# A change to a kernel

A Trainium2 kernel in raw Bass. Each change is traced through the code before it is run; then its result is given, and at the end why.

## The inputs

From the reference program:

~~~python
D_MODEL = 2048
BATCH = 1
SEQ = 256
DEPTH = 2
CHUNK = 64
N_META = 16
Q_BLOCK = 128
N_MIXERS = 4
NORM_EPS = 1e-6
LN_EPS = 1e-5
SWA_HEADS = 32
SWA_KV_HEADS = 8
SWA_GROUP = SWA_HEADS // SWA_KV_HEADS
SWA_HEAD_DIM = D_MODEL // SWA_HEADS
SWA_WINDOW = 128
SWA_WINDOW_CHUNKS = SWA_WINDOW // CHUNK
DIFF_HEAD_DIM = 128
DIFF_HEADS = D_MODEL // (2 * DIFF_HEAD_DIM)
CONV_WIDTH = 31
MLA_HEADS = 16
MLA_Q_RANK = 512
MLA_KV_RANK = 512
MLA_NOPE_DIM = 128
MLA_ROPE_DIM = 64
MLA_V_DIM = 128
ROPE_THETA = 10000.0
D_FF = 4 * D_MODEL
N_SWA_LAYERS = (DEPTH + N_MIXERS - 1) // N_MIXERS
N_DIFF_LAYERS = (DEPTH + N_MIXERS - 2) // N_MIXERS
N_CONV_LAYERS = (DEPTH + N_MIXERS - 3) // N_MIXERS
N_MLA_LAYERS = (DEPTH + N_MIXERS - 4) // N_MIXERS
kernel_name = "hybrid_chunk_causal_interleaved_trunk"
~~~

The reference program's inputs, by name, type and shape:

~~~text
x: float32 [1, 256, 2048]
meta_tokens: float32 [16, 2048]
mix_pre_g: float32 [2, 2048]
mix_post_g: float32 [2, 2048]
ffn_pre_g: float32 [2, 2048]
ffn_post_g: float32 [2, 2048]
swa_w_in: float32 [1, 2048, 3072]
swa_sinks: float32 [1, 32]
swa_w_out: float32 [1, 2048, 2048]
diff_w_in: float32 [1, 2048, 6144]
diff_lam_q1: float32 [1, 128]
diff_lam_k1: float32 [1, 128]
diff_lam_q2: float32 [1, 128]
diff_lam_k2: float32 [1, 128]
diff_subln_g: float32 [1, 256]
diff_w_out: float32 [1, 2048, 2048]
conv_w_pw1: float32 [0, 2048, 4096]
conv_b_pw1: float32 [0, 4096]
conv_w_dw: float32 [0, 31, 2048]
conv_b_dw: float32 [0, 2048]
conv_ln_g: float32 [0, 2048]
conv_ln_b: float32 [0, 2048]
conv_w_pw2: float32 [0, 2048, 2048]
conv_b_pw2: float32 [0, 2048]
mla_w_in: float32 [0, 2048, 1088]
mla_q_norm_g: float32 [0, 512]
mla_kv_norm_g: float32 [0, 512]
mla_w_uq: float32 [0, 512, 3072]
mla_w_ukv: float32 [0, 512, 4096]
mla_w_out: float32 [0, 2048, 2048]
ffn_w1: float32 [2, 2048, 8192]
ffn_w2: float32 [2, 8192, 2048]
~~~

## The kernel

This version passes the check below. Parts that the changes do not touch are left out, as marked.

~~~python
from contextlib import ExitStack, contextmanager
import math
import numpy as np
import concourse.bass as bass
from concourse import mybir
from concourse.alu_op_type import AluOpType as ALU
F32 = mybir.dt.float32
F32R = mybir.dt.float32r
ACT = mybir.ActivationFunctionType
AX = mybir.AxisListType
P = 128
D = 2048
SEQ = 256
META = 16
L = META + SEQ
KC = D // P
# ... lines 17 to 19 left out
CHUNK = 64
NQ = SEQ // CHUNK
# ... lines 22 to 30 left out
SWA_WIN = 2 * CHUNK
SWA_KEYS = META + SWA_WIN
DIFF_HEADS = 8
PANEL = D // GW
BLOCKS = D_FF // D
G_SWA = 0
G_SWA_Q = G_SWA + KV_GROUPS
G_WOUT0 = G_SWA_Q + PANEL
G_FFN0 = G_WOUT0 + PANEL
G_DIFF = G_FFN0 + 2 * PANEL * BLOCKS
G_WOUT1 = G_DIFF + 3 * DIFF_HEADS
G_FFN1 = G_WOUT1 + PANEL
GROUPS = G_FFN1 + 2 * PANEL * BLOCKS
LAMBDA_INIT = 0.8 - 0.6 * math.exp(-0.3)
GAIN_LOADS = 4
SMALL_LOADS = 4 + 1 + 1
MIX_PRE, MIX_POST, FFN_PRE, FFN_POST = range(4)
ATT0, ATT1, AUX, STAT = 4, 5, 6, 7
SWA_N = [META + CHUNK] + [SWA_KEYS] * 3
SWA_OFF = [0, 80, 224, 368]
DIFF_N = [META + CHUNK * (c + 1) for c in range(NQ)]
DIFF_BANK = [ATT0, ATT1, ATT1, ATT0]
DIFF_OFF = [0, 0, DIFF_N[1], DIFF_N[0]]
DIFF_PAD = [META + P, META + P, META + 2 * P, META + 2 * P]
DIFF_AT = [0, 144, 288, 560]
DIFF_P = 832
H_BLOCKS = [(0, 1), (1, 2)] + [(c, c + 2) for c in range(2, KC, 2)]
Y_STEPS = PANEL + 1
BY_CHUNK = [(g, s) for s in range(UNITS) for g in range(2)]
# ... lines 60 to 66 stand in the diff
    def __init__(self, eng, sem):
        self.eng, self.sem, self.value, self.marks = eng, sem, 0, 0
    def mark(self, instruction):
        instruction.then_inc(self.sem, 1)
        self.value = self.value + 1
        self.marks += 1
    def wait(self):
        self.eng.wait_ge(self.sem, self.value)
    @contextmanager
    def turns(self, i, count, per):
        before, marks = self.value, self.marks
        self.value = before + i * per
        yield
        assert self.marks - marks == per, (self.marks - marks, per)
        self.value, self.marks = before + count * per, marks + count * per
def trunk(nc, a, out):
    ctx = ExitStack()
    with ctx:
        def sb(name, shape, dt=F32):
            return ctx.enter_context(nc.sbuf_tensor(name, shape, dt))
        def sem(name):
            return ctx.enter_context(nc.semaphore(name))
        ps = ctx.enter_context(nc.psum_tensor("ps", [P, 8, 512], F32))
        raw = sb("raw", [P, UNITS, UK, GW])
        w_hi = sb("w_hi", [P, UNITS, UK, GW], F32R)
        w_lo = sb("w_lo", [P, UNITS, UK, GW], F32R)
        h = sb("h", [P, KC, L])
        x_hi = sb("x_hi", [P, KC, L], F32R)
        x_lo = sb("x_lo", [P, KC, L], F32R)
# ... lines 96 to 108 left out
        fold = sb("fold", [P, CHUNK])
# ... lines 110 to 114 left out
        lam_exp = sb("lam_exp", [P, 2])
        map_sign = sb("map_sign", [P, 1])
# ... lines 117 to 154 left out
        coef = sb("coef", [P, NQ, CHUNK])
# ... lines 156 to 163 left out
        def swa_o(t, e):
            return ps[0:SWA_DH, ATT0 + t, :].rearrange("p (c e r) -> p c e r", c=NQ, e=2)[:, :, e, :]
        def swa_z(z, e, tile):
            return z[CHUNK * e:CHUNK * (e + 1), tile, META:L].rearrange("p o (c r) -> p (o c) r", c=NQ)
        def meta_o(e):
            return ps[0:SWA_DH, STAT, 2 * P:3 * P].rearrange("p (g e t r) -> p g e t r", g=2, e=2, t=2)[:, :, e, :, :]
        def meta_z(z, e, tiles):
            return z[CHUNK * e:CHUNK * (e + 1), tiles, 0:META].rearrange("p (g t) r -> p g t r", g=2)
# ... lines 172 to 190 left out
        cols_done = sem("cols_done")
        sinks_ready = sem("sinks_ready")
        cols_ready = sem("cols_ready")
        lam_ready = sem("lam_ready")
# ... lines 195 to 198 left out
        h_sq_ready = sem("h_sq_ready")
# ... lines 200 to 217 left out
        v_ready = sem("v_ready")
# ... lines 219 to 263 left out
        A = slice(0, L)
        @block.sync
        def _(sp):
# ... lines 267 to 274 left out
            def load_two(G, srcs, order):
                for i, (g, s) in enumerate(order):
                    if G == G_SWA and i == UNITS:
# ... lines 278 to 292 left out
            load_two(G_SWA, [swa_cols(D), swa_cols(D + GW)], BY_CHUNK)
            load(G_SWA + 2, swa_cols(D + 2 * GW))
            load(G_SWA + 3, swa_cols(D + 3 * GW))
# ... lines 296 to 330 left out
        def _(pool):
# ... lines 332 to 338 left out
            pool.affine_select(out=fold[:, :], in_=fold[:, :], compare_op=ALU.not_equal, fill=1.0,
                               base=0, pattern=[[-1, CHUNK]], channel_multiplier=1).then_inc(consts, 1)
            pool.wait_ge(consts, 5)
            pool.affine_select(out=fold[:, :], in_=fold[:, :], compare_op=ALU.not_equal, fill=1.0,
                               base=-CHUNK, pattern=[[-1, CHUNK]], channel_multiplier=1).then_inc(consts, 1)
            pool.memset(q[:, :], 0.0).then_inc(zeroed, 1)
            pool.memset(q_meta[:, :], 0.0).then_inc(zeroed, 1)
            pool.memset(p_win[:, :, 0, META + CHUNK:], 0.0).then_inc(zeroed, 1)
            pool.memset(p_keys[:, :, :, :], 0.0).then_inc(zeroed, 1)
            pool.memset(pt_mq[:, :], 0.0).then_inc(zeroed, 1)
            def h_sum(B):
                pool.wait_ge(h_sq_ready, KC * B + 2)
                pool.tensor_tensor(pre_sum[:, :], y[:, 0, :], y[:, 1, :], ALU.add).then_inc(summed, 1)
                for c in range(2, KC):
                    pool.wait_ge(h_sq_ready, KC * B + c + 1)
                    pool.wait_ge(summed, (KC - 1) * B + c - 1)
                    pool.tensor_tensor(pre_sum[:, :], pre_sum[:, :], y[:, c, :], ALU.add).then_inc(summed, 1)
                pool.wait_ge(summed, (KC - 1) * (B + 1))
# ... lines 357 to 378 left out
        def _(pe):
# ... lines 380 to 407 left out
            def group(G, parity, hi, lo, tok, ready=None, at=None):
                for s in range(UNITS):
                    unit(UNITS * G + s, s, G, s, parity, hi, lo, tok, ready)
                    for work in (at or {}).get(s, ()):
                        work()
# ... lines 413 to 417 left out
            def x_chunk(B):
                return lambda c: pe.wait_ge(x_ready, KC * B + c + 1)
            def pre_stat_sum(B, n=L):
                pe.wait_ge(pre_sum_ready, B + 1)
# ... lines 422 to 430 left out
                    src = sq if ended else sq_sum
                    last = pe.matmul(ps[:, STAT, 0:n], ones[:, :], src[:, m, tok], start=(m == 0 and not ended),
                                     stop=(m == GT - 1 and ended))
                if ended:
                    last.then_inc(post_stat, 1)
            pe.wait_ge(consts, 6)
            pe.wait_ge(gains_in, 16 * GAIN_LOADS)
            pe.transpose(ps[:, 0, 0:P], gain_rows[:, :], ident[:, :]).then_inc(cols_done, 1)
            def x_turn(chunks):
                for c in chunks:
                    half, c_half = c // (KC // 2), c % (KC // 2)
                    if c_half == 0:
                        pe.wait_ge(rows_in[half], 16 * 3)
                    if c >= 4:
                        pe.wait_ge(h_ready, c - 3)
                    b = 4 + c % 4
                    pe.transpose(ps[:, b, 0:META], meta_rows[half][:, P * c_half:P * (c_half + 1)],
                                 ident[0:META, 0:META])
                    for r in range(2):
                        last = pe.transpose(ps[:, b, META + P * r:META + P * (r + 1)],
                                            rows[:, r, P * c:P * (c + 1)], ident[:, :])
                    last.then_inc(turned, 1)
            def lambda_turn():
                pe.wait_ge(small_in, 16 * SMALL_LOADS)
                pe.wait_ge(h_ready, KC)
                pe.transpose(ps[:, ATT1, 0:6], lam_rows[:, :], ident[0:6, 0:6]).then_inc(cols_done, 1)
            def lambda_sums():
# ... lines 458 to 464 stand in the diff
                for w in range(3):
                    t0 = META + CHUNK * w
                    pe.transpose(ps[:, ATT0 + j, P * w:P * (w + 1)], src[:, t0:t0 + P], ident[:, :])
                last = pe.transpose(ps[:, ATT0 + j, 3 * P:4 * P], v_first[:, P * j:P * (j + 1)], ident[:, :])
                last.then_inc(v_turned, 1)
            def swa_scores(j, g):
                pe.wait_ge(q_ready, 2 * j + g + 1)
                n = 4 * j + 2 * g
                if not isinstance(n, int) or n > 0:
                    pe.wait_ge(o_ready, n)
                k0 = (2 * j + g) * L
                for t in range(2):
                    for c in range(NQ):
                        qc = q[:, P * (NQ * t + c):P * (NQ * t + c + 1)]
                        keys = [(0, SWA_N[c])] if c < 2 else [(0, META), (META + CHUNK * (c - 1), SWA_WIN)]
                        col = SWA_OFF[c]
                        for at, nk in keys:
                            last = pe.matmul(ps[:, ATT0 + t, col:col + nk], qc, k_all[:, bass.ds(k0 + at, nk)],
                                             start=True, stop=True)
                            col += nk
                    last.then_inc(s_done, 1)
            def meta_scores(j):
                for g in range(2):
                    last = pe.matmul(ps[:, STAT, META * g:META * (g + 1)], q_meta[:, :],
                                     k_all[:, bass.ds((2 * j + g) * L, META)], start=True, stop=True)
                last.then_inc(ms_done, 1)
            def swa_turn(n):
                for t in range(2):
                    pe.wait_ge(pn_ready, n + t + 1)
                    for c in range(NQ):
                        last = pe.transpose(ps[:, ATT0 + t, P * c:P * (c + 1)], p_win[:, t, c, META:], ident[:, :])
# ... lines 496 to 500 left out
            def swa_values(j, g):
# ... lines 502 to 504 left out
                for t in range(2):
                    pe.wait_ge(pt_win_ready, n + t + 1)
                    pe.sem_inc(begun, 1)
                    for c in range(NQ):
                        cols = slice(P * c, P * (c + 1))
                        o = ps[0:SWA_DH, ATT0 + t, cols]
                        dv = slice(SWA_DH * g, SWA_DH * (g + 1))
                        pe.matmul(o, vz[:, c, dv], pt_keys[:, t, :],
                                  start=True, stop=False)
                        win = slice(P * max(c - 1, 0) + SWA_DH * g, P * max(c - 1, 0) + SWA_DH * (g + 1))
                        last = pe.matmul(o, vw[:, win], pt_win[:, t, cols], start=False, stop=True)
                    last.then_inc(pv_done, 1)
            def meta_turn(j):
                pe.wait_ge(mpn_ready, j + 1)
                pe.transpose(ps[0:META, STAT, P:2 * P], p_meta[:, :], ident[:, :]).then_inc(mpt_done, 1)
            def meta_values(j):
                pe.wait_ge(mpt_ready, j + 1)
                pe.sem_inc(begun, 1)
                for g in range(2):
                    last = pe.matmul(ps[0:SWA_DH, STAT, 2 * P + CHUNK * g:2 * P + CHUNK * (g + 1)],
                                     vz[:, 0, SWA_DH * g:SWA_DH * (g + 1)],
                                     pt_mq[:, CHUNK * g:CHUNK * (g + 1)], start=True, stop=True)
                last.then_inc(mpv_done, 1)
            def first(j):
                return {0: [lambda: swa_scores(j, 0)], 2: [lambda: swa_turn(4 * j)],
                        3: [lambda: swa_values(j, 0)]}
            def second(j):
                return {0: [lambda: swa_scores(j, 1), lambda: meta_scores(j)],
# ... lines 533 to 542 stand in the diff
            with pe.Fori(1, SWA_PAIRS) as j:
                group(G_SWA_Q + 2 * j, 0, x_hi, x_lo, A, at=second(j - 1))
                group(G_SWA_Q + 2 * j + 1, 1, x_hi, x_lo, A, at=first(j))
            def panel(G, hi, lo, tok, ready=None, order=None, at=None):
                if order:
                    two_groups(G, order, hi, lo, tok, ready, at)
                else:
                    group(G, 0, hi, lo, tok, ready)
                    group(G + 1, 1, hi, lo, tok)
                with pe.Fori(1, PANEL // 2 - 1) as i:
                    group(G + 2 * i, 0, hi, lo, tok)
                    group(G + 2 * i + 1, 1, hi, lo, tok)
                group(G + PANEL - 2, 0, hi, lo, tok)
            def mlp(G, layer, tok, B, p):
                n = tok.stop - tok.start
                def z_chunk(b):
                    z0 = PANEL * (BLOCKS * layer + b)
                    return lambda c: pe.wait_ge(z_ready, z0 + c // GT + 1) if c % GT == 0 else None
                def blocks(b, ready=None, order=None, at=None):
                    G1 = G + 2 * PANEL * b
                    panel(G1, x_hi, x_lo, tok, ready, order, at)
                    group(G1 + PANEL - 1, 1, x_hi, x_lo, tok)
                    panel(G1 + PANEL, z_hi, z_lo, tok, z_chunk(b))
                blocks(0, x_chunk(B), BY_CHUNK, {6: [lambda: pre_stat_sum(B, n)]})
                group(G + 2 * PANEL - 1, 1, z_hi, z_lo, tok)
                with pe.Fori(1, BLOCKS - 1) as b:
                    blocks(b)
                    group(G + 2 * PANEL * b + 2 * PANEL - 1, 1, z_hi, z_lo, tok)
# ... lines 571 to 582 left out
            panel(G_WOUT0, z_hi, z_lo, A, z_parts, LATE_LAST, at)
            last_group(G_WOUT0 + PANEL - 1, A, 0)
            mlp(G_FFN0, 0, A, 1, 1)
# ... lines 586 to 594 left out
            def diff_scores(hd):
                pe.wait_ge(dq_ready, hd + 1)
                for m in range(2):
                    half = slice(CHUNK * m, CHUNK * (m + 1))
                    for c in range(NQ):
                        last = pe.matmul(ps[half, DIFF_BANK[c], DIFF_OFF[c]:DIFF_OFF[c] + DIFF_N[c]],
                                         dq[:, m, CHUNK * c:CHUNK * (c + 1)],
                                         k[:, m, 0:DIFF_N[c]], start=True, stop=True)
                last.then_inc(ds_done, 1)
            def diff_turn(hd):
                pe.wait_ge(coef_ready, hd + 1)
                for c in range(NQ):
                    cols = slice(CHUNK * c, CHUNK * (c + 1))
# ... lines 608 to 610 left out
                    last = pe.matmul(ps[0:META, ATT0, cols], p_diff[:, at:at + META], coef[:, c, :],
                                     start=True, stop=True)
                    if c >= 2:
                        last = pe.matmul(ps[:, ATT0, GW + CHUNK * (c - 2):GW + CHUNK * (c - 1)],
# ... lines 615 to 617 left out
            def diff_values(hd):
# ... lines 619 to 621 left out
                for f in range(2):
# ... lines 623 to 626 left out
                    last = pe.matmul(ps[:, STAT, SEQ * f + 2 * CHUNK:SEQ * (f + 1)], v[:, 1, cols],
                                     pt_win[:, 1, 0:2 * CHUNK], start=False, stop=True)
                last.then_inc(dpv_done, 1)
            def diff_stat(hd):
                pe.wait_ge(o_sq_ready, hd + 1)
                for f in range(2):
                    last = pe.matmul(ps[:, ATT0, 0:SEQ], ones[:, :], o_sq[:, f, :], start=(f == 0), stop=(f == 1))
                last.then_inc(o_stat, 1)
            pe.wait_ge(pads_zeroed, 2)
            two_groups(G_DIFF, BY_CHUNK, x_hi, x_lo, A, x_chunk(2), {6: [lambda: pre_stat_sum(2)]})
            first = lambda hd: {0: [lambda: diff_scores(hd)], 2: [lambda: diff_turn(hd)], 3: [lambda: diff_values(hd)]}
            second = lambda hd: {0: [lambda: diff_stat(hd)]}
            def head(hd, o, at=None):
                G = G_DIFF + 2 + 3 * hd
                group(G, o, x_hi, x_lo, X, at=at)
                group(G + 1, 1 - o, x_hi, x_lo, A, at=first(hd))
                group(G + 2, o, x_hi, x_lo, A, at={**second(hd), 1: [lambda: dv_turn(hd + 1)]})
# ... lines 644 to 648 left out
            group(G_DIFF + 2 + 3 * hd, 1, x_hi, x_lo, X)
# ... lines 650 to 658 left out
                if n >= 4:
                    pe.wait_ge(out_ready, n - 3)
                for i in range(4):
                    last = pe.transpose(ps[:, n % 4, P * i:P * (i + 1)],
                                        h[:, 4 * c4 + i, META + P * r:META + P * (r + 1)], ident[:, :])
                last.then_inc(out_turned, 1)
        @block.scalar
        def _(act):
            own = Tally(act, sca)
            def split_hi(G, s):
                act.wait_ge(landed[s], 16 * (G + 1))
                if not isinstance(G, int) or G > 0:
                    act.wait_ge(units_used, UNITS * (G - 1) + s + 1)
                act.activation(w_hi[:, s], raw[:, s], ACT.Copy).then_inc(hi_ready, 1)
            def slot(G, at=None, following=UNITS):
                for s in range(UNITS):
                    if s < following:
                        split_hi(G + 1, s)
                    for work in (at or {}).get(s, ()):
                        work()
            def two_slots(G, at):
                slot(G, at)
                slot(G + 1, {i - UNITS: work for i, work in at.items()})
            def x_split(B, c, gain):
                act.wait_ge(h_ready, KC * B + c + 1)
                act.activation(x_hi[:, c, :], h[:, c, :], ACT.Copy,
                               scale=gains[:, gain + c:gain + c + 1]).then_inc(x_hi_ready, 1)
# ... lines 686 to 698 stand in the diff
                               scale=1.0 / D).then_inc(pre_std, 1)
            eps_norm = eps[:, 0:1]
            eps_ln = eps[:, 1:2]
            for i, name in enumerate(("mix_pre_g", "mix_post_g", "ffn_pre_g", "ffn_post_g")):
                act.dma_start(gain_rows[2 * KC * i:2 * KC * (i + 1), :],
                              a[name].rearrange("l (c p) -> (l c) p", p=P)).then_inc(gains_in, 16)
            act.wait_ge(eps_ready, 3)
            use_table(ACT.Sqrt)
            act.wait_ge(cols_ready, 1)
            operand(0, G_SWA, column(MIX_PRE, 0, 0))
            def swa_exp(n):
                for t in range(2):
                    act.wait_ge(neg_ready, n + t + 1)
                    for c in range(NQ):
                        act.activation(p_win[:, t, c, 0:SWA_N[c]],
                                       ps[:, ATT0 + t, SWA_OFF[c]:SWA_OFF[c] + SWA_N[c]], ACT.Exp,
                                       bias=neg[:, t, c:c + 1], scale=SWA_DH ** -0.5,
                                       accum_out=total[:, t, c:c + 1])
                    act.activation(e_sink[:, t, :], neg[:, t, :], ACT.Exp,
                                   bias=sink_at(n, t)).then_inc(p_ready, 1)
            def sink_at(n, t):
                return sink[:, bass.ds(n + t, 1)]
            def meta_exp(j):
                act.wait_ge(mneg_ready, j + 1)
                for g in range(2):
                    half = slice(CHUNK * g, CHUNK * (g + 1))
                    act.activation(p_meta[half, :], ps[half, STAT, META * g:META * (g + 1)], ACT.Exp,
                                   bias=mq[half, 2:3], scale=SWA_DH ** -0.5, accum_out=mq[half, 3:4])
                act.activation(mq[:, 4:5], mq[:, 2:3], ACT.Exp,
                               bias=sink_meta[:, bass.ds(j, 1)]).then_inc(mp_ready, 1)
            def swa_pt_keys(i):
                act.wait_ge(pk_done, i + 1)
                act.activation(pt_keys[:, :, :], ps[:, AUX, 0:2 * P].rearrange("p (t r) -> p t r", t=2),
                               ACT.Copy).then_inc(pt_keys_ready, 1)
            def swa_o_hi(n):
                for t in range(2):
                    act.wait_ge(pv_done, n + t + 1)
                    for e in range(2):
                        last = act.activation(swa_z(z_hi, e, bass.ds(n + t, 1)), swa_o(t, e), ACT.Copy)
                    last.then_inc(o_hi_ready, 1)
            def meta_o_hi(j):
                act.wait_ge(mpv_done, j + 1)
                for e in range(2):
                    last = act.activation(meta_z(z_hi, e, bass.ds(4 * j, 4)), meta_o(e), ACT.Copy)
                last.then_inc(mo_hi_ready, 1)
            def first(j):
                n = 4 * j
                return {0: [lambda: swa_exp(n)], 2: [lambda: swa_pt_keys(2 * j)], 3: [lambda: swa_o_hi(n)]}
            def second(j):
                n = 4 * j + 2
# ... lines 749 to 759 stand in the diff
                slot(G_SWA_Q + 2 * j, second(j - 1))
                slot(G_SWA_Q + 2 * j + 1, first(j))
            def y_square(p, i, gain):
                act.wait_ge(y_ready, Y_STEPS * p + i + 1)
                act.activation(sq[:, :, :], y[:, bass.ds(GT * i, GT), :], ACT.Square).then_inc(y_sq_ready, 1)
                act.wait_ge(y_sq_ready, Y_STEPS * p + i + 1)
                for m in range(GT):
                    y_gain(bass.ds(GT * i + m, 1), bass.ds(gain + GT * i + m, 1))
            def y_gain(chunk, at):
                act.activation(y[:, chunk, :], y[:, chunk, :], ACT.Copy, scale=gains[:, at]).then_inc(y_gained, 1)
            def final_panel(G, p, gain, following=UNITS - 1, at=None):
                if at is not None:
                    two_slots(G, {**at, FIRST_DONE + 1: [lambda: y_square(p, 0, gain)]})
                    y_square(p, 1, gain)
                with act.Fori(2 if at is not None else 0, PANEL - 1) as i:
                    slot(G + i)
                    y_square(p, i, gain)
                slot(G + PANEL - 1, following=following)
                use_table(ACT.Sqrt)
                for m in range(GT):
                    act.wait_ge(y_ready, Y_STEPS * p + PANEL + m)
                    act.activation(sq[:, m, :], y[:, KC - GT + m, :], ACT.Square).then_inc(y_sq_ready, 1)
                act.wait_ge(y_sq_ready, Y_STEPS * (p + 1))
                for m in range(GT):
                    c = KC - GT + m
                    y_gain(slice(c, c + 1), slice(gain + c, gain + c + 1))
            def post_root(p, tok):
                act.wait_ge(post_stat, p + 1)
# ... lines 788 to 790 left out
            def mlp(G, layer, p, B, n, gain, following=UNITS - 1):
                def hidden(b, i):
                    act.wait_ge(relu_ready, PANEL * (BLOCKS * layer + b) + i + 1)
                    own.mark(act.activation(sq[:, :, :], relu[:, :, :], ACT.Square))
                    own.wait()
# ... lines 796 to 801 left out
                slot(G + 1, {0: [lambda: pre_root(B, n)], 1: [lambda: hidden(0, 0)]})
# ... lines 803 to 812 left out
            def boundary(B, G, p, gain):
                post_root(p, A if p < 2 else X)
                operand(B, G, gain)
# ... lines 816 to 819 left out
            def diff_exp(hd):
                act.wait_ge(dneg_ready, hd + 1)
                for c in range(NQ):
                    last = act.activation(p_diff[:, DIFF_AT[c]:DIFF_AT[c] + DIFF_N[c]],
                                          ps[:, DIFF_BANK[c], DIFF_OFF[c]:DIFF_OFF[c] + DIFF_N[c]], ACT.Exp,
# ... lines 825 to 827 left out
            def diff_pt_meta(hd):
                act.wait_ge(dt_done, hd + 1)
                act.activation(pt_meta[:, :], ps[0:META, ATT0, 0:SEQ], ACT.Copy)
                act.activation(pt_win[:, 1, 0:2 * CHUNK], ps[:, ATT0, SEQ:SEQ + 2 * CHUNK],
                               ACT.Copy).then_inc(dt_meta_ready, 1)
            def diff_square(hd):
                act.wait_ge(dpv_done, hd + 1)
                act.activation(o_sq, ps[:, STAT, :].rearrange("p (f t) -> p f t", f=2),
                               ACT.Square).then_inc(o_sq_ready, 1)
            def diff_root(hd):
                act.wait_ge(o_stat, hd + 1)
                act.activation(std[:, 0:SEQ], ps[:, ATT0, 0:SEQ], ACT.Sqrt, bias=eps_ln,
# ... lines 840 to 843 left out
            slot(G_DIFF + 1, {0: [lambda: pre_root(2), lambda: use_table(ACT.Exp)]})
            first = lambda hd: {0: [lambda: diff_exp(hd), lambda: use_table(ACT.Sqrt)], 2: [lambda: diff_pt_meta(hd)],
                                3: [lambda: diff_square(hd)]}
            second = lambda hd: {0: [lambda: diff_root(hd), lambda: use_table(ACT.Exp), lambda: diff_o_hi(hd)]}
# ... lines 848 to 864 left out
        def _(dve):
            own = Tally(dve, vec)
            def split_lo(G, s):
                dve.wait_ge(hi_ready, UNITS * G + s + 1)
                dve.tensor_tensor(w_lo[:, s], raw[:, s], w_hi[:, s].bitcast(F32), ALU.subtract).then_inc(lo_ready, 1)
            def slot(G, ended=None, at=None, following=UNITS):
                for s in range(UNITS):
                    if s == UNITS - 1 and ended:
                        group_done(G)
                        ended()
                    if s < following:
                        split_lo(G + 1, s)
                    for work in (at or {}).get(s, ()):
                        work()
# ... lines 879 to 891 left out
            def x_lo_split(B, c, gain):
                dve.wait_ge(x_hi_ready, KC * B + c + 1)
                dve.scalar_tensor_tensor(x_lo[:, c, :], h[:, c, :], gains[:, gain + c:gain + c + 1],
                                         x_hi[:, c, :].bitcast(F32), ALU.mult, ALU.subtract).then_inc(x_ready, 1)
            def pre_inverse(B):
                dve.wait_ge(pre_std, B + 1)
                own.mark(dve.reciprocal(rstd[:, :], std[:, :]))
                own.wait()
# ... lines 900 to 902 left out
            own.mark(dve.memset(map_sign[:, :], 1.0))
            dve.wait_ge(cols_done, 1)
            dve.tensor_copy(gains[:, :], ps[:, 0, 0:P]).then_inc(cols_ready, 1)
            for c in range(KC + 1):
                if c < KC:
                    dve.wait_ge(turned, c + 1)
                    dve.tensor_copy(h[:, c, :], ps[:, 4 + c % 4, 0:L]).then_inc(h_ready, 1)
                if c:
                    x_lo_split(0, c - 1, column(MIX_PRE, 0, 0))
                    for u in FIRST_SPLITS.get(c - 1, ()):
                        split_lo(u // UNITS, u % UNITS)
            def sinks():
                dve.wait_ge(cols_done, 2)
                dve.tensor_copy(lam_cols[:, :], ps[:, ATT1, 0:6]).then_inc(cols_ready, 1)
                dve.wait_ge(cols_ready, 2)
                own.mark(dve.tensor_scalar(sub_gain[:, :], lam_cols[:, 4:6], 1.0 - LAMBDA_INIT, None, ALU.mult))
                dve.tensor_tensor(lam_prod[:, :], lam_cols[:, 0:4:2], lam_cols[:, 1:4:2], ALU.mult).then_inc(cols_ready, 1)
                dve.wait_ge(small_in, 16 * SMALL_LOADS)
                for e in range(2):
                    half = slice(CHUNK * e, CHUNK * (e + 1))
                    own.mark(dve.tensor_copy(sink[half, :], sink_rows[half, e:2 * KC:2]))
                dve.wait_ge(consts, 6)
                own.mark(dve.tensor_reduce(chunk_rows[:, :], ident[:, :].rearrange("p (c k) -> p c k", c=NQ)[:, :, 0:META],
                                           AX.X, ALU.add))
                own.mark(dve.tensor_reduce(row_tile[:, :], ident[:, :].rearrange("p (a t b) -> p t a b", a=4, t=2),
                                           AX.XY, ALU.add))
                own.wait()
                for g in range(2):
                    for e in range(2):
                        r = slice(32 * (2 * g + e), 32 * (2 * g + e) + 32)
                        of_tile = [sink_rows[r, 4 * g + 2 * t + e:2 * KC:8] for t in range(2)]
                        own.mark(dve.tensor_scalar(sink_part[r, :], of_tile[0], row_tile[r, 0:1], None, ALU.mult))
                        own.wait()
                        own.mark(dve.scalar_tensor_tensor(sink_meta[r, :], of_tile[1], row_tile[r, 1:2],
# ... lines 937 to 945 stand in the diff
                    for e in range(2):
                        dst = k_heads[CHUNK * e:CHUNK * (e + 1), 4 * i + g:4 * i + g + 3:2, :]
                        last = dve.tensor_tensor(dst, ps[src, 2 * i:2 * i + 2, 0:L],
                                                 rstd[src, :].unsqueeze(1).broadcast_to([CHUNK, 2, L]), ALU.mult)
                last.then_inc(k_ready, 1)
                free(k_ready, i + 1)
            def v_out(i):
                first_v = v_first.rearrange("p (j c k) -> p j c k", j=SWA_PAIRS, c=NQ)[:, 2 * i:2 * i + 2]
                wide = [P, 2, NQ, META_PAD]
                dve.tensor_tensor(first_v, ps[:, 2 * i:2 * i + 2, 0:META_PAD].unsqueeze(2).broadcast_to(wide),
                                  rstd[:, 0:META_PAD].unsqueeze(1).unsqueeze(1).broadcast_to(wide), ALU.mult)
                scaled((relu, sq)[i][:, :, :], i, A).then_inc(v_out_ready, 1)
                free(v_out_ready, i + 1)
            def free(made, value):
                dve.wait_ge(made, value)
                dve.sem_inc(drained, 1)
            def q_out(i, parity):
                for e in range(2):
                    half = slice(CHUNK * e, CHUNK * (e + 1))
                    src = ps[half, 2 * parity:2 * parity + 2, :]
                    qm = q_meta[half, CHUNK * parity:CHUNK * (parity + 1)].rearrange("p (e t r) -> p t e r", e=2, t=2)
                    dve.tensor_tensor(qm[:, :, e, :], src[:, :, 0:META],
                                      rstd[half, 0:META].unsqueeze(1).broadcast_to([CHUNK, 2, META]), ALU.mult)
                    for t in range(2):
                        last = dve.tensor_tensor(qz[half, t, :, e, :],
                                                 src[:, t, META:L].rearrange("p (c r) -> p c r", c=NQ),
                                                 rstd[half, META:L].rearrange("p (c r) -> p c r", c=NQ), ALU.mult)
                last.then_inc(q_ready, 1)
                free(q_ready, i + 1)
            def v_turn_out(j):
                dve.wait_ge(v_turned, j + 1)
                dve.tensor_copy(v_wins[:, 3 * P * j:3 * P * (j + 1)], ps[:, ATT0 + j, 0:3 * P])
                dve.tensor_copy(v_meta[:, P * j:P * (j + 1)], ps[:, ATT0 + j, 3 * P:4 * P]).then_inc(v_ready, 1)
            def swa_max(n):
                for t in range(2):
                    dve.wait_ge(s_done, n + t + 1)
                    b = ATT0 + t
                    dve.tensor_reduce(mx[:, t, 0:1], ps[:, b, 0:SWA_N[0]], AX.X, ALU.max)
                    own.mark(dve.tensor_reduce(mx[:, t, 1:NQ],
                                               ps[:, b, SWA_N[0]:].rearrange("p (c k) -> p c k", k=SWA_KEYS),
                                               AX.X, ALU.max))
                    own.wait()
                    own.mark(dve.tensor_scalar(top[:, t, :], mx[:, t, :], SWA_DH ** -0.5,
                                               sink[:, bass.ds(n + t, 1)], ALU.mult, ALU.max))
                    own.wait()
                    dve.tensor_scalar(neg[:, t, :], top[:, t, :], -1.0, None, ALU.mult).then_inc(neg_ready, 1)
            def meta_max(j):
                dve.wait_ge(ms_done, j + 1)
                for g in range(2):
                    half = slice(CHUNK * g, CHUNK * (g + 1))
                    own.mark(dve.tensor_reduce(mq[half, 0:1], ps[half, STAT, META * g:META * (g + 1)], AX.X, ALU.max))
                own.wait()
                own.mark(dve.tensor_scalar(mq[:, 1:2], mq[:, 0:1], SWA_DH ** -0.5,
                                           sink_meta[:, bass.ds(j, 1)], ALU.mult, ALU.max))
                own.wait()
                dve.tensor_scalar(mq[:, 2:3], mq[:, 1:2], -1.0, None, ALU.mult).then_inc(mneg_ready, 1)
            def swa_norm(n):
                for t in range(2):
                    dve.wait_ge(p_ready, n + t + 1)
                    own.mark(dve.tensor_tensor(denom[:, t, :], total[:, t, :], e_sink[:, t, :], ALU.add))
                    own.wait()
                    own.mark(dve.reciprocal(inv[:, t, :], denom[:, t, :]))
                    own.wait()
# ... lines 1009 to 1013 left out
            def meta_norm(j):
                dve.wait_ge(mp_ready, j + 1)
                own.mark(dve.tensor_tensor(mq[:, 5:6], mq[:, 3:4], mq[:, 4:5], ALU.add))
                own.wait()
                own.mark(dve.reciprocal(mq[:, 6:7], mq[:, 5:6]))
                own.wait()
                dve.tensor_scalar(p_meta[:, :], p_meta[:, :], mq[:, 6:7], None, ALU.mult).then_inc(mpn_ready, 1)
            def swa_pt_win(n):
                for t in range(2):
                    dve.wait_ge(pt_done, n + t + 1)
                    dve.tensor_copy(pt_win[:, t, :], ps[:, ATT0 + t, :]).then_inc(pt_win_ready, 1)
            def meta_pt(j):
                dve.wait_ge(mpt_done, j + 1)
                dve.tensor_copy(pt_mq[0:META, :], ps[0:META, STAT, P:2 * P]).then_inc(mpt_ready, 1)
            def swa_o_lo(n):
                for t in range(2):
                    dve.wait_ge(o_hi_ready, n + t + 1)
                    for e in range(2):
                        tile = bass.ds(n + t, 1)
                        last = dve.tensor_tensor(swa_z(z_lo, e, tile), swa_o(t, e), swa_z(z_hi, e, tile).bitcast(F32),
                                                 ALU.subtract)
                    last.then_inc(o_ready, 1)
            def meta_o_lo(j):
                dve.wait_ge(mo_hi_ready, j + 1)
                for e in range(2):
                    tiles = bass.ds(4 * j, 4)
                    last = dve.tensor_tensor(meta_z(z_lo, e, tiles), meta_o(e), meta_z(z_hi, e, tiles).bitcast(F32),
                                             ALU.subtract)
                last.then_inc(mo_ready, 1)
            def first(j):
                n = 4 * j
                return {0: [lambda: swa_max(n), lambda: swa_norm(n)], 2: [lambda: swa_pt_win(n)],
                        3: [lambda: swa_o_lo(n)]}
            def second(j):
                n = 4 * j + 2
                return {0: [lambda: swa_max(n), lambda: meta_max(j), lambda: swa_norm(n), lambda: meta_norm(j)],
                        2: [lambda: swa_pt_win(n), lambda: meta_pt(j)], 3: [lambda: swa_o_lo(n), lambda: meta_o_lo(j)]}
            dve.wait_ge(zeroed, 5)
            slot(G_SWA + 1, lambda: k_out(1),
                 {0: [lambda: pre_inverse(0), lambda: first_done(G_SWA), lambda: k_out(0)]})
# ... lines 1054 to 1059 stand in the diff
            with dve.Fori(1, SWA_PAIRS) as j, own.turns(j - 1, SWA_PAIRS - 1, SWA_STEPS):
                slot(G_SWA_Q + 2 * j, lambda: q_out(2 * j, 0), second(j - 1))
                slot(G_SWA_Q + 2 * j + 1, lambda: q_out(2 * j + 1, 1), first(j))
            def y_sum(p, i):
                dve.wait_ge(y_sq_ready, Y_STEPS * p + i + 1)
                own.wait()
                own.mark(dve.tensor_tensor(sq_sum[:, :, :], sq_sum[:, :, :], sq[:, :, :], ALU.add))
                own.wait()
                dve.sem_inc(y_sum_ready, 1)
            def tiles_of(i):
                return bass.ds(GT * i, GT)
            def columns(tok):
                return tok.stop - tok.start
            def final_panel(G, p, tok, add, following=UNITS - 1, at=None):
                def y_out(i, parity):
                    dst, src = y[:, tiles_of(i), tok], ps[:, 2 * parity:2 * parity + 2, 0:columns(tok)]
                    if add:
                        dve.tensor_tensor(dst, dst, src, ALU.add).then_inc(y_ready, 1)
                    else:
                        dve.tensor_copy(dst, src).then_inc(y_ready, 1)
                    free(y_ready, Y_STEPS * p + i + 1)
                own.mark(dve.memset(sq_sum[:, :, :], 0.0))
                if at is not None:
                    two_slots(G, lambda: (y_out(0, 0), y_sum(p, 0)), lambda: y_out(1, 1), at)
                    y_sum(p, 1)
                start = 1 if at is not None else 0
                with dve.Fori(start, PANEL // 2 - 1) as i, own.turns(i - start, PANEL // 2 - 1 - start, 2):
                    for o in range(2):
# ... lines 1088 to 1091 left out
                def last_tiles():
                    dve.wait_ge(tile_done, p + 1)
                    for m in range(GT):
# ... lines 1095 to 1097 left out
                        if add:
                            dve.tensor_tensor(dst, dst, src, ALU.add).then_inc(y_ready, 1)
# ... lines 1100 to 1104 left out
            def boundary(B, G, p, pre, tok):
                def operand(c0, c1):
                    for c in range(c0, c1):
                        x_lo_split(B, c, pre)
# ... lines 1109 to 1111 left out
                own.mark(dve.reciprocal(rpost[:, tok], std[:, tok]))
                own.wait()
                n = columns(tok)
                for b, (c0, c1) in enumerate(H_BLOCKS):
                    some = slice(c0, c1)
                    dve.wait_ge(y_gained, KC * p + c1)
                    own.mark(dve.tensor_tensor(y[:, some, tok], y[:, some, tok],
                                               rpost[:, tok].unsqueeze(1).broadcast_to([P, c1 - c0, n]), ALU.mult))
                    if pre is not None and b:
                        operand(*H_BLOCKS[b - 1])
                    own.wait()
                    dve.tensor_tensor(h[:, some, tok], h[:, some, tok], y[:, some, tok],
                                      ALU.add).then_inc(h_ready, c1 - c0)
                if pre is not None:
                    operand(*H_BLOCKS[-1])
            def mlp(G, layer, p, B, tok, following):
# ... lines 1128 to 1133 left out
                def z_split(b, i):
                    dve.wait_ge(z_hi_ready, number(b, i))
                    dve.tensor_tensor(z_lo[:, tiles_of(i), :], sq[:, :, :], z_hi[:, tiles_of(i), :].bitcast(F32),
                                      ALU.subtract).then_inc(z_ready, 1)
# ... lines 1138 to 1144 left out
                def down(b):
                    G2 = G + 2 * PANEL * b + PANEL
                    def y_add(i, parity):
                        dst, src = y[:, tiles_of(i), tok], ps[:, 2 * parity:2 * parity + 2, 0:n]
                        if isinstance(b, int) and b == 0:
                            own.mark(dve.tensor_copy(dst, src))
                        else:
                            own.mark(dve.tensor_tensor(dst, dst, src, ALU.add))
                        own.wait()
# ... lines 1154 to 1157 left out
                slot(G + 1, lambda: up_out(number(0, 1), 1),
                     {0: [lambda: pre_inverse(B), lambda: first_done(G), lambda: up_out(number(0, 0), 0)],
# ... lines 1160 to 1168 left out
            final_panel(G_WOUT0, 0, A, False, at=second(SWA_PAIRS - 1))
            boundary(1, G_FFN0, 0, column(FFN_PRE, 0, 0), A)
            mlp(G_FFN0, 0, 1, 1, A, UNITS - 1)
            boundary(2, G_DIFF, 1, column(MIX_PRE, 1, 0), A)
# ... lines 1173 to 1179 left out
            def diff_max(hd):
# ... lines 1181 to 1184 left out
                own.mark(last)
                own.wait()
                dve.tensor_scalar(neg[:, 0, :], mx[:, 0, :], -(P ** -0.5), None, ALU.mult).then_inc(dneg_ready, 1)
            def diff_coef(hd):
                dve.wait_ge(dp_ready, hd + 1)
                own.mark(dve.reciprocal(inv[:, 0, :], total[:, 0, :]))
                own.wait()
                for c in range(NQ):
                    last = dve.tensor_scalar(coef[:, c, :], fold[:, :], inv[:, 0, c:c + 1], map_sign[:, 0:1],
# ... lines 1194 to 1198 left out
            def diff_norm(hd):
                dve.wait_ge(o_std, hd + 1)
                own.mark(dve.reciprocal(o_inv, std[:, 0:SEQ]))
                own.wait()
# ... lines 1203 to 1206 left out
            def diff_o_lo(hd):
                dve.wait_ge(do_hi_ready, hd + 1)
                dve.tensor_tensor(z_lo[:, bass.ds(2 * hd, 2), X], o_norm, z_hi[:, bass.ds(2 * hd, 2), X].bitcast(F32),
                                  ALU.subtract).then_inc(do_ready, 1)
            slot(G_DIFF + 1, lambda: tiles_out(k, 1, A, dk_ready, 1),
                 {0: [lambda: pre_inverse(2), lambda: first_done(G_DIFF), lambda: tiles_out(vt, 0, A, dvt_ready, 1)]})
            first = lambda hd: {0: [lambda: diff_max(hd), lambda: diff_coef(hd)], 2: [lambda: diff_pt_win(hd)]}
            second = lambda hd: {0: [lambda: diff_norm(hd), lambda: diff_o_lo(hd)]}
            def head(hd, o, at=None):
                G = G_DIFF + 2 + 3 * hd
                slot(G, lambda: tiles_out(dq, o, X, dq_ready, hd + 1), at)
                slot(G + 1, lambda: tiles_out(vt, 1 - o, A, dvt_ready, hd + 2), first(hd))
                slot(G + 2, lambda: tiles_out(k, o, A, dk_ready, hd + 2), {**second(hd), 1: [lambda: dv_out(hd + 1)]})
# ... lines 1220 to 1246 left out
~~~

## The check

Each version is built for the chip and then run in the instruction-level simulator with its race detector on. The run must end, and the outputs must be finite and agree with the reference within bounds. A version can fail by a data race, a semaphore race, a deadlock, NaN or inf, wrong values, a read of memory that it has not written, or a refusal by the build. The simulator fills memory that was never written with NaN and refuses most reads of bytes that still belong to an earlier tile.

## Change 1, to the kernel above

~~~diff
--- before.py
+++ after.py
@@ -60,7 +60,7 @@
 LATE_LAST = [(g, s) for g in range(2) for s in range(UNITS - 1)] + [(0, UNITS - 1), (1, UNITS - 1)]
 FIRST_DONE = 6
 SPLITS = {3: [3], 7: [4], 11: [5, 6], 15: [7]}
-FIRST_SPLITS = {5: [0], 7: [1], 9: [2], 11: [3], 13: [4], 15: [5, 6, 7]}
+FIRST_SPLITS = {3: [0], 6: [1], 8: [2], 10: [3], 12: [4], 15: [5, 6, 7]}
 def column(which, layer, c):
     return which * 2 * KC + layer * KC + c
 class Tally:
@@ -458,7 +458,7 @@
                 pe.wait_ge(cols_ready, 3)
                 pe.wait_ge(h_ready, KC)
                 pe.matmul(ps[:, ATT0, 0:2], ones[:, :], lam_prod[:, :], start=True, stop=True).then_inc(cols_done, 1)
-            x_turn(range(0, 10))
+            x_turn(range(0, 8))
             def v_turn(j):
                 pe.wait_ge(v_out_ready, j // 2 + 1)
                 src = v_tiles(j)
@@ -533,10 +533,10 @@
                         2: [lambda: swa_turn(4 * j + 2), lambda: meta_turn(j)],
                         3: [lambda: swa_values(j, 1), lambda: meta_values(j)]}
             two_groups(G_SWA, BY_CHUNK, x_hi, x_lo, A, x_chunk(0), {
-                0: [lambda: x_turn(range(10, 12))], 1: [lambda: x_turn(range(12, 16))],
+                0: [lambda: x_turn(range(8, 11))], 1: [lambda: x_turn(range(11, 14))], 2: [lambda: x_turn(range(14, 16))],
                 6: [lambda: pre_stat_sum(0)], 7: [lambda_turn]})
-            group(G_SWA + 2, 0, x_hi, x_lo, A, at={0: [lambda_sums]})
-            group(G_SWA + 3, 1, x_hi, x_lo, A, at={1: [lambda: v_turn(0)], 2: [lambda: v_turn(1)]})
+            group(G_SWA + 2, 0, x_hi, x_lo, A)
+            group(G_SWA + 3, 1, x_hi, x_lo, A, at={0: [lambda_sums], 1: [lambda: v_turn(0)], 2: [lambda: v_turn(1)]})
             group(G_SWA_Q, 0, x_hi, x_lo, A, at={1: [lambda: v_turn(2)], 2: [lambda: v_turn(3)]})
             pe.wait_ge(v_ready, SWA_PAIRS)
             group(G_SWA_Q + 1, 1, x_hi, x_lo, A, at=first(0))
@@ -686,13 +686,17 @@
             def operand(B, G, gain):
                 for c in range(KC):
                     x_split(B, c, gain)
-                    h_square(c)
+                    if B == 0:
+                        h_square(c, c + 1)
+                    for c0, c1 in H_BLOCKS:
+                        if B and c1 == c + 1:
+                            h_square(c0, c1)
                     for u in (SPLITS if B else FIRST_SPLITS).get(c, ()):
                         split_hi(G + u // UNITS, u % UNITS)
             def use_table(func):
                 act.activation(table[:, 0:1], table[:, 1:2], func)
-            def h_square(c):
-                act.activation(y[:, c, :], h[:, c, :], ACT.Square).then_inc(h_sq_ready, 1)
+            def h_square(c0, c1):
+                act.activation(y[:, c0:c1, :], h[:, c0:c1, :], ACT.Square).then_inc(h_sq_ready, c1 - c0)
             def pre_root(B, n=L):
                 act.wait_ge(pre_stat, B + 1)
                 act.activation(std[:, L - n:L], ps[:, STAT, 0:n], ACT.Sqrt, bias=eps_norm,
@@ -749,11 +753,11 @@
                 return {0: [lambda: swa_exp(n), lambda: meta_exp(j)], 2: [lambda: swa_pt_keys(2 * j + 1)],
                         3: [lambda: swa_o_hi(n), lambda: meta_o_hi(j)]}
             slot(G_SWA + 1, {0: [lambda: pre_root(0), lambda: use_table(ACT.Exp)]})
-            act.wait_ge(cols_done, 3)
-            act.activation(lam_exp[:, :], ps[:, ATT0, 0:2], ACT.Exp).then_inc(lam_ready, 1)
             act.wait_ge(sinks_ready, 1)
             slot(G_SWA + 2)
             slot(G_SWA + 3)
+            act.wait_ge(cols_done, 3)
+            act.activation(lam_exp[:, :], ps[:, ATT0, 0:2], ACT.Exp).then_inc(lam_ready, 1)
             slot(G_SWA_Q)
             slot(G_SWA_Q + 1, first(0))
             with act.Fori(1, SWA_PAIRS) as j:
@@ -937,9 +941,6 @@
                                                           sink_part[r, :], ALU.mult, ALU.add))
                 own.wait()
                 dve.sem_inc(sinks_ready, 1)
-                dve.wait_ge(lam_ready, 1)
-                own.mark(dve.scalar_tensor_tensor(map_sign[CHUNK:P, :], lam_exp[CHUNK:P, 1:2], -LAMBDA_INIT,
-                                                  lam_exp[CHUNK:P, 0:1], ALU.add, ALU.subtract))
             def k_out(i):
                 for g in range(2):
                     src = slice(CHUNK * g, CHUNK * (g + 1))
@@ -1054,6 +1055,10 @@
             sinks()
             slot(G_SWA + 2, lambda: v_out(0))
             slot(G_SWA + 3, lambda: v_out(1), {1: [lambda: v_turn_out(0)], 2: [lambda: v_turn_out(1)]})
+            dve.wait_ge(lam_ready, 1)
+            own.wait()
+            own.mark(dve.scalar_tensor_tensor(map_sign[CHUNK:P, :], lam_exp[CHUNK:P, 1:2], -LAMBDA_INIT,
+                                              lam_exp[CHUNK:P, 0:1], ALU.add, ALU.subtract))
             slot(G_SWA_Q, lambda: q_out(0, 0), {1: [lambda: v_turn_out(2)], 2: [lambda: v_turn_out(3)]})
             slot(G_SWA_Q + 1, lambda: q_out(1, 1), first(0))
             SWA_STEPS = 21
~~~

### Trace

1. Hunks, in order.
 - `FIRST_SPLITS` moves the weight splits: u=0 from 5 to 3, 1 to 6, 2 to 8, 3 to 10, 4 to 12. It affects ACT and DVE streams, `hi_ready`, `lo_ready`.
 - `x_turn(range(0, 8))` replaces `range(0, 10)`; banks 4 to 7, `turned`, `h_ready`.
 - The remaining turns go to steps 0, 1, 2 of `two_groups`. `lambda_sums` moves from group G_SWA+2 to G_SWA+3, key 0; bank ATT0=4, `cols_done`.
 - `h_square` takes a range; for B>0 it runs per `H_BLOCKS` entry, with `h_sq_ready` raised by `c1 - c0`.
 - The ACT read of bank 4 into `lam_exp` moves behind `slot(G_SWA + 3)`.
 - The DVE `map_sign` update leaves `sinks()` and goes behind `slot(G_SWA + 3, ...)`.

2. Geometry. `FIRST_SPLITS` names u 0 to 7 for two groups and group keys run 0 to 3, so UNITS is 4. `BY_CHUNK` then has 8 positions: 0 and 1 need x chunks 0-3, 2 and 3 chunks 4-7, 4 and 5 chunks 8-11, 6 and 7 the rest. The body of `two_groups` is left out; slots by position are taken from the `load_two` enumeration.

3. Can the new turn order deadlock? PE runs turns 0-7, unit 0, turns 8-10, unit 1, turns 11-13, unit 2, turns 14-15, unit 3.
 - Unit 0 needs u=0: ACT at c=3, DVE in loop c=4, which waits `turned` 5. Turns 0-7 give 8.
 - Turn 10 waits `h_ready` 7, the copy in loop c=6.
 - Unit 1 needs u=1: ACT c=6, DVE loop c=7, `turned` 8; 11 is available.
 - Turn 13 waits `h_ready` 10, from loop c=9, `turned` 10; 11 is available.
 - Unit 2 needs u=2: loop c=9.
 - Turn 15 waits `h_ready` 12, loop c=11, `turned` 12; 14 is available.
 - Unit 3 needs u=3: ACT c=10, DVE loop 11.
 - u=4 on ACT at c=12 waits `units_used` 1 and `h_ready` 13; unit 0 is past, and turn 12 follows unit 1, which needs only u=1.
 - u=7 at c=15 waits `units_used` 4, and unit 3 needs nothing beyond u=3.
 No cycle appears.

4. Do the turns collide on banks 4 to 7? Turn c writes bank 4+c%4 after `h_ready` c-3, which is the completed copy of chunk c-4 out of that same bank. `pre_stat_sum(0)` in bank 7 waits `pre_sum_ready`, which rests on all 16 squares and so on all `h` copies. `lambda_turn` waits `h_ready` KC. Closed by these waits.

5. Does the ranged square break the Pool sum or `y`? For B=1, block (2,4) runs after `x_split(1, 3)`, which waited `h_ready` 16+4. DVE raises `h_ready` with the addition that reads `y` in that block, so overwriting `y` is ordered. `h_sq_ready` reaches 16+2 after (1,2), where `h_sum` starts, then 20 after (2,4); the wait for c=2 is 19 and passes only once both chunks are written. The last block (14,16) makes 32. Closed.

6. Who touches bank 4 between the lambda matmul and its read? The writer is `pe.matmul(ps[:, ATT0, 0:2], ones[:, :], lam_prod[:, :], ...)`, now after unit 0 of group G_SWA+3. The same group has `1: [lambda: v_turn(0)]`, which writes `ps[:, ATT0 + j, P * w:P * (w + 1)]` with j=0: bank 4, columns 0:128 at w=0, then on to column 511. Columns 0:2 are included. `v_turn` waits only `v_out_ready` 1; nothing printed in it waits `lam_ready`.

7. Can the ACT read still come before that overwrite? `act.wait_ge(cols_done, 3)` would permit it, but the instruction now stands after `slot(G_SWA + 3)`. That slot calls `split_hi(4, s)` for s=0..3, each waiting `act.wait_ge(units_used, UNITS * (G - 1) + s + 1)`: 13, 14, 15, 16. Value 16 means the fourth unit of group 3 is used. PE order in that group is unit 0, `lambda_sums`, unit 1, `v_turn(0)`, unit 2, `v_turn(1)`, unit 3. The line raising `units_used` is left out, but its numbering ties 16 to unit 3. The Trainium skill's TensorE page states that MATMULs start and complete in program order, and that a transpose is a MATMUL in transpose mode. So at the read, bank 4 holds transposed V on every schedule.

8. Did the old order protect this? There the exp stood before ACT's `slot(G_SWA + 2)`, which makes the weights for group 3; unit 1 of group 3, and thus `v_turn(0)`, could not run before it. The move removes that protection.

9. Is it a hang instead? `v_turn(0)` needs `v_out_ready` 1, raised at the end of DVE's `slot(G_SWA + 2, lambda: v_out(0))`, which needs group 2 only. `lambda_sums` needs `cols_ready` 3, given inside `sinks()`. DVE's new `lam_ready` wait comes after `v_out(1)`, and ACT reaches the exp after unit 3. All proceed.

10. Is it reported as a race? The overwriting transposes and the ACT read are ordered, through unit 3 and `units_used`. The next writer of bank 4, `swa_scores(0, 0)`, follows unit 0 of G_SWA_Q+1, whose weights come from ACT's `slot(G_SWA_Q)`, after the exp. `v_turn_out(0)` on DVE reads bank 4 too and no printed wait orders it against the ACT read. The Trainium skill's PSUM page counts simultaneous reads by these two engines as a collision. In time, the DVE copy can begin right after `v_turn(0)`, while ACT waits through unit 2, `v_turn(1)`, unit 3 and a split, so overlap is unlikely.

11. What follows in values? `lam_exp` becomes exp of V at dims 0 and 1 per token, finite for normalised activations. `map_sign[64:128]` becomes exp(v1) - LAMBDA_INIT - exp(v0), different in each partition, rather than the constant minus lambda. `diff_coef` multiplies the second softmax map by it in all eight heads, so layer 1 attention is off by order one. The added `own.wait()` orders the `map_sign` memset, and the update stands outside `own.turns`, so `SWA_STEPS` is unaffected.

12. Forecast: the turn schedule and ranged squares hold. The certain fault is the lambda sums overwritten by `v_turn(0)` before ACT reads them, giving finite wrong outputs. A bank conflict between the two readers is a lesser possibility.

Verdict before the run: it gives wrong values (chance of passing: 3 in 100).

### Result

The version failed with a data race.

~~~text
PsumBankConflict: PSUM bank conflict (core 0): Activation READ(ps) and the earlier DVE READ(ps) both use PSUM bank 4, partitions 0-31, and nothing orders them: the earlier instruction is DVE instruction #83 and engine Activation is only synchronized with DVE instructions through #79.
Prior Instruction I-15190 : DVE TensorCopy out=[dt.float32@y_set+2176:[[4352, 128], [1, 128]]] in=[dt.float32@ps_set+2432:[[4096, 128], [1, 128]]]  update:S[v_ready]++1
Current Instruction I-13440 : ACT Activation wait:S[cols_done]>=3 out=[dt.float32@lam_exp_set:[[2, 128], [1, 2]]] in=[dt.float32@ps_set+2048:[[4096, 128], [1, 2]], 0, 1, 0] func=ActivationFunctionType.Exp  update:S[lam_ready]++1
~~~

## Trying a fix

Step 10 found this conflict: I-15190 is `v_turn_out(0)`'s copy of bank 4 columns 384 to 511, I-13440 the moved exp with `cols_done` 3. Steps 6 to 8 found the root: `v_turn(0)` needs `lam_ready`, and the exp must precede `slot(G_SWA + 3)`.

~~~diff
--- before.py
+++ after.py
@@ -537,5 +537,6 @@
                 6: [lambda: pre_stat_sum(0)], 7: [lambda_turn]})
             group(G_SWA + 2, 0, x_hi, x_lo, A)
-            group(G_SWA + 3, 1, x_hi, x_lo, A, at={0: [lambda_sums], 1: [lambda: v_turn(0)], 2: [lambda: v_turn(1)]})
+            group(G_SWA + 3, 1, x_hi, x_lo, A, at={0: [lambda_sums], 1: [lambda: pe.wait_ge(lam_ready, 1), lambda: v_turn(0)],
+                                                   2: [lambda: v_turn(1)]})
             group(G_SWA_Q, 0, x_hi, x_lo, A, at={1: [lambda: v_turn(2)], 2: [lambda: v_turn(3)]})
             pe.wait_ge(v_ready, SWA_PAIRS)
@@ -756,7 +757,7 @@
             act.wait_ge(sinks_ready, 1)
             slot(G_SWA + 2)
-            slot(G_SWA + 3)
             act.wait_ge(cols_done, 3)
             act.activation(lam_exp[:, :], ps[:, ATT0, 0:2], ACT.Exp).then_inc(lam_ready, 1)
+            slot(G_SWA + 3)
             slot(G_SWA_Q)
             slot(G_SWA_Q + 1, first(0))
~~~

The exp completes before PE overwrites bank 4, and `v_turned` carries that order to the DVE copy. ACT has split all of group 3 before it waits for `lambda_sums`, which PE issues before its own new wait, so no cycle forms. Only this wait links PE to `lam_ready`; its single increment suffices. The main remaining risk is a fault in the later ranged squares, where `h_sq_ready` rises by 2, which the stopped run may not have reached. Chance of passing: 87 in 100.

The patched version passed the check.

The run confirms the ordering, and the outputs agree with the reference; it was not run on a chip. The patch cures both faults but gives up the Exp's place behind `slot(G_SWA + 3)`. "must precede" is too strong: with this wait, before `split_hi(4, 2)` would do. The Exp as step 0 work of `slot(G_SWA + 2)` is another place by the printed order. Neither placement was run, and both rest on the left-out line that raises `units_used` or on the left-out body of `unit`. "Only this wait" holds for printed lines. No hunk was tested alone.

## Why change 1 failed

The Trainium skill's PSUM page counts simultaneous ScalarE and VectorE reads of one bank and quadrant as a collision, so two reads need an order as well. Two things gave it before the change: the Exp stood ahead of the splits for group 3, which `v_turn(0)` and its copy-out follow, and `sinks()` held DVE at `lam_ready`. The change put both the Exp and that wait later, so neither orders the copy-out after the Exp any more. Timing aside, a chip running the failing version would compute a wrong lambda (not run).

The trace in hindsight. Step 10 found the exact pair and wrote that "no printed wait orders it against the ACT read", then gave it little weight because "overlap is unlikely". The race detector asks for an order, not for an overlap in time, so the missing order was enough.

Step 12 therefore ranked the faults wrongly: the conflict is raised at the Exp itself, before any output can be compared.

Step 8 was right about ACT's former position, which ordered the DVE copy too, through unit 1 and `v_turn(0)`. It passed over the second protection, the removed `dve.wait_ge(lam_ready, 1)` in `sinks()`.

The overwrite of steps 6 and 7 follows from the printed order and the `units_used` value 16, whose raising line is left out, but the failing run stopped before its wrong output could show. The patched version does not have it: PE waits for `lam_ready` before `v_turn(0)`. Its pass also agrees with steps 3 to 5 on the turn schedule and the ranged squares.

To carry over. When a PSUM read or its completion wait is moved later, check every other engine's access to the same bank and quadrant, reads included, for an ordering by waits. An unordered pair is a finding under this checker even where the timing makes overlap improbable.
